# two-layer network of gated dilated attention, neighbourhood attention and convolution

A Trainium2 kernel in raw Bass, and a series of changes to it. Each change is traced through the code, then its result is given.

Each of two layers projects the activations into 29 tiles of 128 x 512, nine of them before the attention loop (PRE) and the rest at one tile per two slots. TensorE forms the weight products from high and low float32r halves in PSUM, and VectorE empties the banks, takes score maxima and turns blocks. ScalarE runs the exponentials, the tanh gates and the PSUM copies of transposed probabilities, while GpSimd adds squares, multiplies the rotary half in zsw and loads weights. SP moves biases, raw weights and value blocks, the latter through the DRAM tensor v_way. There is no automatic scheduler: every engine follows its own program, and counting semaphores such as acc_free, m_ready, t_ready, p_blocks and pv_done order the engines.

## The inputs

The reference program's inputs, by name, type and shape:

~~~text
x: float32 [1, 512, 1024]
norm_g: float32 [2, 1024]
w_in: float32 [2, 1024, 3712]
na_rpb: float32 [2, 4, 15, 31]
conv_w: float32 [2, 31, 384]
conv_b: float32 [2, 384]
conv_ln_g: float32 [2, 384]
conv_ln_b: float32 [2, 384]
pw_w: float32 [2, 384, 384]
pw_b: float32 [2, 384]
w_out: float32 [2, 1024, 1024]
final_g: float32 [1024]
~~~

## The kernel

This version passes the check below. Parts that the changes do not touch are left out, as marked.

~~~python
from contextlib import ExitStack
import numpy as np
import concourse.bass as bass
from concourse import mybir
F32 = mybir.dt.float32
F32R = mybir.dt.float32r
ALU = mybir.AluOpType
ACT = mybir.ActivationFunctionType
P = 128
SEQ = 512
D = 1024
DEPTH = 2
GRID_W = 64
ROWS = SEQ // GRID_W
HD = 64
NA_HEADS, DIL_HEADS = 4, 6
WIN_COLS = 16
PATTERNS = ((128, 1), (512, 4), (2048, 16))
CLASSES = PATTERNS[1][1]
REACH = PATTERNS[0][0] // 2
CONV_CH = 384
TAPS = 31
HALO = TAPS // 2
EPS = 1e-6
NEG = -1e30
KD = D // P
CT = CONV_CH // P
QT = SEQ // P
IN_TILES = [("cb", 0), ("bq", 0), ("ca", 0), ("bk", 0), ("cb", 1), ("ca", 1), ("bq", 1), ("cb", 2), ("bk", 1),
            ("ca", 2), ("bv", 0), ("bq", 2), ("bg", 0),
            ("bk", 2), ("bv", 1), ("bg", 1), ("bv", 2),
            ("aq", 0), ("ak", 0), ("av", 0), ("bg", 2),
            ("aq", 1), ("ak", 1), ("av", 1), ("ag", 0),
            ("ag", 1), ("cg", 0), ("cg", 1), ("cg", 2)]
PART_AT = {"aq": 0, "ak": 256, "av": 512, "ag": 768, "bq": 1024, "bk": 1408, "bv": 1792, "bg": 2176,
           "ca": 2560, "cb": 2944, "cg": 3328}
N_IN = len(IN_TILES)
PRE = 9
N_CH = N_IN + CT + KD
SPL = 5
RAW = 4
AHEAD = SPL - 2
CAST_AHEAD = SPL - 1
RAW_AHEAD = AHEAD + RAW
assert N_CH % SPL == 0
def by_engines(c):
    return c < PRE
PAIRS = 5
DPAIRS = DIL_HEADS // 2
UPP = 8
UNITS = PAIRS * UPP
LAG = 2
PROBS = LAG + 2
SLOTS = UNITS + LAG + 1
DUNITS = DPAIRS * UPP
LOCAL, BATCH = UNITS - DUNITS, 4
Y_OF_PAIR = [2, 3, 4, 0, 1]
K_ORDER = [2, 3, 4, 0, 5, 6, 7, 1]
NAW = 32
NA_LO = [0, 8, 24, 32]
NKEY = ROWS * NAW
BLK = 32
NA_STEP = P // 2
NA_BLOCKS = (SEQ - P) // NA_STEP + 1
PCLS = P // CLASSES
NEAR = 2 * P
DKEY = NEAR + P
NEAR_LO = [min(max(P * b - REACH, 0), SEQ - NEAR) // CLASSES for b in range(QT)]
assert BLK == PCLS and all(d == 1 or d % CLASSES == 0 for _, d in PATTERNS)
BIASES, BIAS_RING, BIAS_AT = UNITS - DUNITS, 6, 14
PREP = 8 + CT * TAPS + 4 * CT
P_G, P_W, P_B = 0, 8, 8 + CT * TAPS
P_LG, P_LB, P_PB = P_B + CT, P_B + 2 * CT, P_B + 3 * CT
TOGETHER = 2
PARTS = [(0, 0, 2), (1, 0, 2), (0, 2, 5), (1, 2, 5), (0, 5, KD), (1, 5, KD), (2, 0, KD // 2), (2, KD // 2, KD)]
FIRST = 3
ON_SCALAR = 1
PARTS_AT = {0: [0], 1: [1], 2: [2, 3], 5: [4, 5], KD: [6, 7]}
X_GROUPS = [(0, 1), (1, 2), (2, 3), (3, 5), (5, 6), (6, 8)]
X_ORDER = [list(range(KD))] + [[2, 3, 4, 0, 5, 6, 1, 7]] * (DEPTH - 1)
WARM = 10
EARLY = RAW_AHEAD
SUMS = [(0, 1, 0), (2, 3, 0), (4, 5, 0), (0, 2, 2), (6, 7, 0), (4, 6, 5), (0, 4, 6)]
COL_HALF, BC_HALF = (5, 2), (6, 3)
X_LATE = 6
W_BEFORE_Y = [1, 2]
LN_SUM, LN_MEAN, LN_COL, LN_BC, LN_SILU = 24, 25, 28, 30, 31
def taps_in(c=None, n=None):
    if c is not None:
        if c < IN_TILES.index(("ca", 0)):
            return 0
        return 3 if c < PRE - 1 else 2
    if n <= UPP // 2:
        return 2
    return 3 if n <= 12 else 4
def unit(n):
    return n // UPP, n % 2, (n % UPP) // 2
def build(nc, xT, w_in, w_pw, w_out, prm, gfin, nabias, lncnt, rope, out):
    with ExitStack() as ctx:
        def sb(name, shape, dt=F32):
            return ctx.enter_context(nc.sbuf_tensor(name, shape, dt))
        def bank(name):
            return ctx.enter_context(nc.psum_tensor(name, [P, SEQ], F32))
        def sem(name):
            return ctx.enter_context(nc.semaphore(name))
# ... lines 106 to 117 left out
        v_way = nc.dram_tensor("v_way", (DEPTH, PAIRS, BLK, P // BLK, CLASSES * NA_BLOCKS * BLK), F32, kind="Internal").ap()
        zc = sb("zc", [P, 2, SEQ])
        ub = sb("ub", [P, CT * (SEQ + 2 * HALO) + SEQ])
        u = ub[:, 0:CT * (SEQ + 2 * HALO)].rearrange("p (j t) -> p j t", j=CT)
        acc2 = ub[:, CT * (SEQ + 2 * HALO):]
        s_hi = sb("s_hi", [P, CT, SEQ], F32R)
        s_lo = sb("s_lo", [P, CT, SEQ], F32R)
        th = sb("th", [P, SEQ])
        prob = sb("prob", [P, PROBS, SEQ])
        pT = sb("pT", [P, 2, QT, SEQ])
        raw = pT[:, :, :, :].rearrange("p r a (b t) -> p (r a b) t", t=P).rearrange("p (r k) t -> p r k t", r=RAW)
        bias = sb("bias", [P, 2, NKEY])
        sq = sb("sq", [P, 2, SEQ])
        zs, zsw = sq[:, 0, :], sq[:, 1, :]
        ssq = sb("ssq", [P, SEQ])
# ... lines 133 to 221 left out
        MISC_COL, MISC_BC = 0, 1
        MISC_MEAN, MISC_LCOL, MISC_LBC = 2, 3, 4
        MISC_L = 5
        PAIRS_BEFORE = [0, 0, 2, 3, 3]
        USES_BEFORE = [2, 2, 3, 5, 5]
        ROPES = 2 * DPAIRS
        ADD_L = (KD - 1) + 2 * (CT - 1)
        LN_ADDS = KD - 1 + CT - 1
        SQ_L = KD + CT
        STEPS = CT * (TAPS + 1)
# ... lines 232 to 238 left out
        def landed(l, c):
            return 16 * sum(not by_engines(d % N_CH) for d in range(c % SPL, N_CH * l + c + 1, SPL))
        def nth(l, c):
            return sum(by_engines(d % N_CH) == by_engines(c) for d in range(N_CH * l + c + 1))
        def nth_split(l, c):
            return nth(l, c) - FIRST
        def part_of(i):
            c, first, end = PARTS[i]
            return c, slice(first, end)
        def part_with(c, k):
            return next(i for i, (d, first, end) in enumerate(PARTS) if d == c and first <= k < end) + 1
        def rows_of(c):
            return CT if N_IN <= c < N_IN + CT else KD
# ... lines 252 to 254 left out
        def gate_at(c):
            return 2 * (c - PRE) + 2
        TH_SEQ = [key for _, _, key in sorted(
            [(LN_SILU + 2 * j, 0, ("ln", j)) for j in range(CT)] +
            [(gate_at(c), 1, t) for c, t in enumerate(IN_TILES) if t[0][1] == "g"])]
        TH_L = len(TH_SEQ)
        Y_OF_GATE = {"ag": 0, "bg": 2, "cg": 5}
        def emptied(l, c):
            return ACC0 + N_CH * l + c + 1
        def x_tile(l, k):
            return emptied(l - 1, N_IN + CT + k)
        def bank_of(c):
            return sc[c % 2] if c in (2, 3) else acc[c % 2]
        def v_tile(g):
            return IN_TILES.index(("bv", g) if g < DPAIRS else ("av", g - DPAIRS))
        def rope_of(c):
            kind, j = IN_TILES[c]
            return 2 * j + (kind == "bk") if kind in ("bq", "bk") else None
        def taps_first(c):
            return c in SUM_AT and rope_of(SUM_AT[c]) == 2
        def sum_at(c):
            return c + (2 if c < PRE else 1)
        SUM_AT = {sum_at(c): c for c, t in enumerate(IN_TILES) if t[0] in ("bq", "bk")}
        def tile_at(n):
            return PRE + n // 2, n % 2 == 1
        ROW_BANKS = [tuple(sc), (acc[0], acc[1], tp, misc)]
        ROW_PARTS = [(0, [0]), (0, [1]), (0, [2]), (0, [3]), (1, [0]), (1, [1]), (1, [2, 3])]
        LAST_PAIR = ROW_PARTS[2]
        LAST = DEPTH - 1
        OUT0 = N_IN + CT
        ROOTS = 2 * DEPTH
        QUADS = P // BLK
        V_STORED = 16 * QUADS
        def v_moves(g):
            return 2 * QUADS if g < DPAIRS else QUADS
        def v_landed(l, g):
            pairs = [(m, p) for m in range(l + 1) for p in range(PAIRS) if p % 2 == g % 2 and (m, p) <= (l, g)]
            return sum(16 * v_moves(p) for _, p in pairs)
        V_STORES = {4: 0, 12: 1, 16: 2, 23: 3, 31: 4}
        V_LOADS = {5: 0, 13: 1, 17: 2, 24: 3, 36: 4}
        X_TILES = [(0, KD // 2), (KD // 2, KD)]
        BY_SP = [QUADS // 2] * (LOCAL // BATCH - 1) + [QUADS - 1]
        P_MOVES = {30 + 4 * q + i: (q, i) for q in range(LOCAL // BATCH) for i in range(QUADS)}
        P_MOVED, P_MOVED_TOO = ([16 * QUADS * n for n in BY_SP], [16 * QUADS * (QUADS - n) for n in BY_SP])
        PV_LOCAL = 39
        X_BLOCKS = {26: 0}
        X_MOVES = {27 + i: (0, i) for i in range(QUADS)}
        X_MOVED = 16 * QUADS * QUADS
        def by_chunk(t):
            return t.rearrange("p (r m t) -> p r m t", r=CLASSES, t=BLK)
        def v_columns(g):
            return CLASSES * NA_BLOCKS * BLK if g < DPAIRS else SEQ
        def by_class(t):
            return t.rearrange("p (r a) -> p r a", r=CLASSES)
        def in_order(t):
            return t.rearrange("p (a r) -> p r a", r=CLASSES)
        def near_block(b, half):
            first, odd = divmod(NEAR_LO[b] + PCLS * half, PCLS)
            return first + (QT if odd else 0)
        def na_block(b, half):
            return ROWS * NA_LO[b] // NA_STEP + 2 * half
        def p_of(n):
            if n < DUNITS:
                return prob[:, n % PROBS, 0:DKEY]
            return prob[:, :, :].rearrange("p r t -> p (r t)")[:, NKEY * (n % BATCH):NKEY * (n % BATCH + 1)]
        def p_turned(q):
            return vs[:, 0:2 * SEQ] if q == 2 else (prob[:, 2:4, :], sq, None, zc)[q][:, :, :].rearrange("p r t -> p (r t)")
        def p_there(q):
            return pT[:, :, :, :].rearrange("p r a t -> p (r a t)")[:, BATCH * NKEY * q:BATCH * NKEY * (q + 1)]
        def x_turned(half):
            first, end = X_TILES[half]
            return x[:, first:end, :].rearrange("p k t -> p (k t)").rearrange("p (i b) -> p i b", i=QUADS)
        def row_x(a, half):
# ... lines 328 to 336 left out
        def _(sp):
            def load(l, c):
                m = nth(l, c) - 1
                if l and c < RAW:
                    sp.wait_ge(tile_done, N_CH * (l - 1) + N_IN + CT + c + 1)
                elif RAW <= m < RAW + FIRST:
                    sp.wait_ge(part_lo, part_with(m - RAW, KD - 1))
                elif m >= RAW + FIRST:
                    sp.wait_ge(lo_ready, m - RAW + 1 - FIRST)
                sp.dma_start(raw[:, m % RAW, :, :], w_in[l, c]).then_inc(raw_in[m % RAW], 16)
            def load_next(l, c):
                f = follows(l, c + RAW_AHEAD)
                if f is not None and by_engines(f[1]):
                    load(*f)
            def load_part(i):
                c, part = part_of(i)
                sp.dma_start(raw[:, c, part, :], w_in[0, c][:, part, :]).then_inc(part_in[i], 16)
            def swap(l, r):
                sp.wait_ge(acc_free, emptied(l, IN_TILES.index(("bk" if r % 2 else "bq", r // 2))))
                for h in range(4):
                    o = 32 * (h ^ 1)
                    sp.dma_start(zsw[32 * h:32 * h + 32, :], zs[o:o + 32, :]).then_inc(swap_in, 16)
            def store_v(l, g):
                sp.wait_ge(v_blocks, PAIRS * l + g + 1)
                for i in range(QUADS):
                    n = v_columns(g)
                    sp.dma_start(v_way[l, g, :, i, 0:n], vB[BLK * i:BLK * (i + 1), 0:n]).then_inc(v_stored, 16)
            def load_v(l, g):
                sp.wait_ge(v_stored, V_STORED * (PAIRS * l + g + 1))
                if PAIRS * l + g >= 2:
                    sp.wait_ge(pv_done, PAIRS * l + max(g - 1, 0))
                for j in range(QUADS):
                    to = v[BLK * j:BLK * (j + 1), g % 2]
# ... lines 370 to 380 left out
            def move_p(l, q, i):
                sp.wait_ge(p_blocks, LOCAL * l + BATCH * (q + 1))
                sp.wait_ge(pv_done, PAIRS * l + DPAIRS)
                for j in range(BY_SP[q]):
                    sp.dma_start(p_there(q)[BLK * j:BLK * (j + 1), NKEY * i:NKEY * (i + 1)],
                                 p_turned(q)[BLK * i:BLK * (i + 1), NKEY * j:NKEY * (j + 1)]).then_inc(p_moved[q], 16)
# ... lines 387 to 392 left out
            def load_bias(l, b):
                m = BIASES * l + b
                if m >= BIAS_RING:
                    used = m - BIAS_RING
                    sp.wait_ge(m_ready, UNITS * (used // BIASES) + DUNITS + used % BIASES + 1)
                sp.dma_start(bias_of(m), nabias[l, b]).then_inc(bias_in[m % BIAS_RING], 16)
            for i, (first, end) in enumerate(X_GROUPS):
                for pt in PARTS_AT.get(first, ()):
                    if pt != ON_SCALAR:
                        load_part(pt)
                sp.dma_start(x[:, first:end, :], xT[:, first:end, :]).then_inc(x_in[i], 16)
            for pt in PARTS_AT[KD]:
                load_part(pt)
            sp.dma_start(cs[:, :, :], rope).then_inc(const_in, 16)
            load(0, 3)
            sp.dma_start(cnt[:, :], lncnt).then_inc(const_in, 16)
            for c in range(RAW, RAW_AHEAD):
                load(0, c)
            for l in range(DEPTH):
                for c in range(PRE):
                    if (r := rope_of(c)) is not None:
                        swap(l, r)
                    load_next(l, c)
                for n in range(UNITS):
                    c, ends = tile_at(n)
                    if ends and (r := rope_of(c)) is not None:
                        swap(l, r)
                    if BIAS_AT <= n < BIAS_AT + BIAS_RING:
                        load_bias(l, n - BIAS_AT)
                    if DUNITS + 2 <= n < DUNITS + 2 + BIASES - BIAS_RING:
                        load_bias(l, n - DUNITS - 2 + BIAS_RING)
                    if n in V_STORES:
                        store_v(l, V_STORES[n])
# ... lines 426 to 451 left out
        def _(pe):
            def products(c, a_hi, a_lo, first=0, end=None, order=None, ready=None, used=None):
                slot, to, K = c % SPL, bank_of(c), rows_of(c)
                end = K if end is None else end
                for i in range(first, end):
                    k = i if order is None else order[i]
                    if ready is not None:
                        pe.wait_ge(ready[0], ready[1] + i + 1)
                    nc.tensor.matmul(to[:, :], w_hi[:, slot, k, :], a_hi[:, k, :], start=i == 0, stop=False)
                    nc.tensor.matmul(to[:, :], w_lo[:, slot, k, :], a_hi[:, k, :], start=False, stop=False)
                    last = nc.tensor.matmul(to[:, :], w_hi[:, slot, k, :], a_lo[:, k, :], start=False, stop=i == K - 1)
                    if i == K - 1:
                        last.then_inc(tile_done, 1)
                    elif used is not None:
                        last.then_inc(used, 1)
            def open_tile(l, c):
                if l == 0 and c < FIRST:
                    pe.wait_ge(part_lo, part_with(c, 0))
                elif by_engines(c):
                    pe.wait_ge(lo_ready, nth_split(l, c))
                else:
                    pe.wait_ge(wlo_in[(N_CH * l + c) % SPL], landed(l, c))
                if c in (2, 3):
                    if l:
                        pe.wait_ge(m_ready, UNITS * l)
                else:
                    pe.wait_ge(acc_free, emptied(l, c - (4 if c in (4, 5) else 2)))
            def in_tile(l, c, first=0, end=KD, ready=None):
                if first == 0:
                    open_tile(l, c)
                elif l == 0 and c < FIRST:
                    pe.wait_ge(part_lo, part_with(c, first))
                products(c, act_hi, act_lo, first, end, order=X_ORDER[l], ready=ready)
# ... lines 485 to 539 left out
            def scores(l, n):
                g, _, b = unit(n)
                if n % UPP == 0:
                    if g < DPAIRS:
                        pe.wait_ge(qk_ready, ROPES * l + 2 * (g + 1))
                    else:
                        pe.wait_ge(acc_free, emptied(l, IN_TILES.index(("ak", g - DPAIRS))))
                if n:
                    pe.wait_ge(m_ready, UNITS * l + n)
                def product(b, r, h, first, end, keys_of):
                    own, rows = slice(HD * h, HD * (h + 1)), slice(BLK * r, BLK * (r + 1))
                    return nc.tensor.matmul(sc[2 * (b % 2) + h][rows, first:end],
                                            queries[own, g % 2, b * P + BLK * r:b * P + BLK * (r + 1)],
                                            keys_of(keys[own, g % 2, :]), start=True, stop=True)
                for b in range(b, b + 2):
                    if g < DPAIRS:
                        def near(t):
                            t = t.rearrange("p (r a) -> p r a", r=CLASSES)[:, :, NEAR_LO[b]:NEAR_LO[b] + 2 * PCLS]
                            return t.rearrange("p r (u a) -> p u r a", u=2)
                        for r in range(CLASSES):
                            for h in range(2):
                                product(b, r, h, 0, NEAR, near)
                        for r in range(CLASSES):
                            for h in range(2):
                                last = product(b, r, h, NEAR, DKEY, lambda t: t[:, P * r:P * (r + 1)])
                                if r == CLASSES - 1:
                                    last.then_inc(s_ready, 1)
                    else:
                        for r in range(QUADS):
                            for h in range(2):
                                last = product(b, r, h, 0, NKEY,
                                               lambda t: t[:, ROWS * NA_LO[b]:ROWS * NA_LO[b] + NKEY])
                                if r == QUADS - 1:
                                    last.then_inc(s_ready, 1)
            def turn(l, n):
                g, h, b = unit(n)
                pe.wait_ge(p_ready, UNITS * l + n + 1)
                if DUNITS * l + n:
                    pe.wait_ge(pt_ready, DUNITS * l + n)
                for i in range(DKEY // P):
                    last = nc.tensor.transpose(tp[:, i * P:(i + 1) * P],
                                               prob[:, n % PROBS, i * P:(i + 1) * P], ident[:, :])
                last.then_inc(t_ready, 1)
            def v_of(g, i, block):
                return v[:, g % 2, i, BLK * block:BLK * (block + 1)]
            def values(l, g):
                if g < DPAIRS:
                    pe.wait_ge(pt_ready, DUNITS * l + UPP * (g + 1))
                else:
                    for q in range(UPP // BATCH * (g - DPAIRS), UPP // BATCH * (g - DPAIRS + 1)):
                        pe.wait_ge(p_moved[q], P_MOVED[q] * (l + 1))
                        pe.wait_ge(p_moved_too[q], P_MOVED_TOO[q] * (l + 1))
                pe.wait_ge(v_moved[g % 2], v_landed(l, g))
                pe.wait_ge(misc_free, MISC_L * l + USES_BEFORE[g])
                if g >= 1:
                    pe.wait_ge(pair_final, PAIRS * l + g)
                if g < DPAIRS:
                    def of_class(t, r):
                        return t.rearrange("p (b r a) -> p r b a", b=QT, r=CLASSES)[:, r]
                    for r in range(CLASSES):
                        for i in range(QUADS):
                            nc.tensor.matmul(of_class(ob[BLK * i:BLK * (i + 1), :], r), v_far[:, g % 2, i, BLK * r:BLK * (r + 1)],
                                             of_class(pT[:, BLK * i // HD, 2, :], r), start=r == 0, stop=False)
                    for b in range(QT):
                        for half in range(2):
                            for i in range(QUADS):
                                last = nc.tensor.matmul(ob[BLK * i:BLK * (i + 1), b * P:(b + 1) * P],
                                                        v_of(g, i, near_block(b, half)),
                                                        pT[:, BLK * i // HD, half, b * P:(b + 1) * P], start=False,
                                                        stop=(b, half) == (QT - 1, 1))
                else:
                    for b in range(QT):
                        there = p_there(UPP // BATCH * (g - DPAIRS) + b // 2).rearrange("p (i u h t) -> p u h i t", i=QUADS,
                                                                                    u=BATCH, t=BLK)
                        for half in range(2):
                            for i in range(QUADS):
                                last = nc.tensor.matmul(ob[BLK * i:BLK * (i + 1), b * P:(b + 1) * P],
                                                        v_of(g, i, na_block(b, half)),
                                                        there[:, 2 * (b % 2) + BLK * i // HD, half],
                                                        start=half == 0, stop=half == 1)
                last.then_inc(pv_done, 1)
            def ln_mean(l):
                take_misc(l, MISC_MEAN)
                pe.wait_ge(add_done, ADD_L * l + LN_ADDS)
                nc.tensor.matmul(misc[:, :], mean_w[:, :], ssq[:, :], start=True, stop=True).then_inc(misc_ready, 1)
            pe.wait_ge(consts, 5)
            for _ in range(WARM):
                nc.tensor.matmul(misc[:, 0:P], ones[:, :], ident[:, :], start=True, stop=True)
            for l in range(DEPTH):
                if l == 0:
                    pe.wait_ge(acc_free, emptied(0, -2))
                    for i in range(KD):
                        first_products(i)
# ... lines 633 to 638 left out
                    if half == BC_HALF[l]:
                        norm_bc(l, MISC_BC, 2 * l + 1)
                scores(l, 0)
                for n in range(SLOTS):
                    if n < UNITS:
                        in_tile(l, tile_at(n)[0], n % 2 * KD // 2, (n % 2 + 1) * KD // 2)
                        if n + 1 < UNITS and (n + 1) % 4 == 0:
                            scores(l, n + 1)
                    else:
                        c = N_IN + n - UNITS
                        open_tile(l, c)
                        pe.wait_ge(slo_ready, CT * (l + 1))
                        products(c, s_hi, s_lo)
                    if n >= UPP + LAG and n % UPP == LAG and n <= DUNITS + LAG:
                        values(l, n // UPP - 1)
                    if n == PV_LOCAL:
                        values(l, DPAIRS)
                    if LAG <= n < DUNITS + LAG:
                        turn(l, n - LAG)
                    if n == LN_MEAN:
                        ln_mean(l)
# ... lines 660 to 682 left out
        def _(act):
            def negate(l, c):
                K = rows_of(c)
# ... lines 686 to 711 left out
            def ln_squares(l, j):
                act.wait_ge(misc_free, MISC_L * l + MISC_MEAN + 1)
                if j >= 2:
                    act.wait_ge(add_done, ADD_L * l + LN_ADDS + 1)
                nc.scalar.activation(sq[:, j % 2, :], y[:, KD - CT + j, :], ACT.Square).then_inc(sq_ready, 1)
            def x_hi(l, i):
                k = X_ORDER[l][i]
                x_there(l, k)
                if l:
                    if i < KD - 1:
                        act.wait_ge(act_used, (KD - 1) * (l - 1) + i + 1)
                    else:
                        act.wait_ge(tile_done, N_CH * l)
                nc.scalar.activation(act_hi[:, k, :], x[:, k, :], ACT.Copy,
                                     scale=par[:, P_G + k:P_G + k + 1]).then_inc(xhi_ready, 1)
            def tanh(l, key, src):
                i = TH_SEQ.index(key)
                act.wait_ge(th_used, TH_L * l + i)
                nc.scalar.activation(th[:, :], src, ACT.Tanh).then_inc(th_ready, 1)
            def exps(l, n):
                act.wait_ge(m_ready, UNITS * l + n + 1)
                nc.scalar.activation(p_of(n), p_of(n), ACT.Exp, scale=-1.0, bias=nmx[:, n % 4:n % 4 + 1],
                                     accum_out=den[:, n % 4:n % 4 + 1]).then_inc(e_ready, 1)
            def norm(l, n):
                act.wait_ge(r_ready, UNITS * l + n + 1)
                nc.scalar.activation(p_of(n), p_of(n), ACT.Copy, scale=rden[:, n % 4:n % 4 + 1]).then_inc(p_ready, 1)
            def empty_turn(l, n):
                g, h, b = unit(n)
                act.wait_ge(t_ready, DUNITS * l + n + 1)
                if n % UPP == 0 and g:
                    act.wait_ge(pv_done, PAIRS * l + g)
                nc.scalar.activation(pT[:, h, 0:DKEY // P, b * P:(b + 1) * P],
                                     tp[:, 0:DKEY].rearrange("p (k t) -> p k t", t=P), ACT.Copy).then_inc(pt_ready, 1)
            def y_hi(l, i):
                k = K_ORDER[i]
                if i == 0:
                    act.wait_ge(tile_done, N_CH * l + N_IN)
                if k >= KD - CT:
                    act.wait_ge(acc_free, emptied(l, N_IN + k - (KD - CT)))
                else:
                    act.wait_ge(pair_final, PAIRS * l + Y_OF_PAIR.index(k) + 1)
                nc.scalar.activation(act_hi[:, k, :], y[:, k, :], ACT.Copy).then_inc(yhi_ready, 1)
            def row_squares(a, half):
                act.wait_ge(row_ready, QT * half + a + 1)
                nc.scalar.activation(y[:, QT * half + a, :], res[:, 2 * a + half, :], ACT.Square,
                                     accum_out=ssum[:, QT * half + a:QT * half + a + 1]).then_inc(row_squared, 1)
            def row_scaled(a):
                act.wait_ge(row_gained, a + 1)
                act.wait_ge(pow_ready, ROOTS + a + 1)
                nc.scalar.activation(res[:, 2 * a, :], res[:, 2 * a, :], ACT.Copy,
# ... lines 762 to 769 left out
            def first_hi(i):
                c, part = part_of(i)
                act.wait_ge(part_in[i], 16)
                nc.scalar.activation(w_hi[:, c, part, :], raw[:, c, part, :], ACT.Copy).then_inc(part_hi, 1)
            for l in range(DEPTH):
                for i in range(KD):
                    for pt in PARTS_AT.get(i, ()) if l == 0 else ():
                        first_hi(pt)
                    if i == 0:
                        act.wait_ge(par_in, 16 * (l + 1))
                    x_hi(l, i)
                if l == 0:
# ... lines 782 to 789 left out
                for c in range(PRE):
                    split_next(l, c)
                    kind, j = IN_TILES[c]
                    if kind == "cb":
                        mid = u[:, j, HALO:HALO + SEQ]
                        act.wait_ge(acc_free, emptied(l, c))
                        nc.scalar.activation(mid, mid, ACT.Tanh).then_inc(cbt_ready, 1)
                for n in range(SLOTS):
                    if LAG < n <= DUNITS + LAG:
                        empty_turn(l, n - LAG - 1)
                    if n < UNITS:
                        exps(l, n)
                    if 0 < n <= UNITS:
                        norm(l, n - 1)
# ... lines 804 to 812 left out
                    if phase == 0 and 0 < j <= CT:
                        j -= 1
                        act.wait_ge(th_used, TH_L * l + TH_SEQ.index(("ln", j)) + 1)
                        nc.scalar.activation(s_hi[:, j, :], y[:, KD - CT + j, :], ACT.Copy).then_inc(shi_ready, 1)
                    j, phase = divmod(n - LN_SILU, 2)
                    if phase == 0 and 0 <= j < CT:
                        act.wait_ge(hn_ready, CT * (l + 1))
                        tanh(l, ("ln", j), y[:, KD - CT + j, :])
                    if n and n % 2 == 0 and n <= UNITS:
                        c = tile_at(n - 1)[0]
                        kind, j = IN_TILES[c]
                        if kind in Y_OF_GATE:
                            act.wait_ge(acc_free, emptied(l, c))
                            tanh(l, (kind, j), y[:, Y_OF_GATE[kind] + j, :])
                    if n >= UNITS:
                        y_hi(l, n - UNITS)
                for i in range(SLOTS - UNITS, KD):
                    y_hi(l, i)
                    if i == KD - 2:
                        for c in range(N_IN + CT - 1, N_IN + CT + W_BEFORE_Y[l]):
                            split_next(l, c)
# ... lines 834 to 847 left out
        def _(pool):
            def load_hi(l, c):
                src, K = chunk_src(l, c)
                if N_CH * l + c >= SPL:
                    pool.wait_ge(tile_done, N_CH * l + c - SPL + 1)
                pool.dma_start(w_hi[:, c % SPL, 0:K, :], src).then_inc(whi_in[c % SPL], 16)
            def load_lo(l, c):
                src, K = chunk_src(l, c)
                pool.wait_ge(neg_ready, nth(l, c))
                pool.dma_start(w_lo[:, c % SPL, 0:K, :], src, accum_op=ALU.add).then_inc(wlo_in[c % SPL], 16)
            def hi_next(l, c):
                f = follows(l, c + CAST_AHEAD)
# ... lines 860 to 865 left out
            def add_squares(l, k, base=0):
                sqs, adds = (SQ_L * l, ADD_L * l) if base == 0 else (SQ_L * l + KD, ADD_L * l + LN_ADDS)
                pool.wait_ge(sq_ready, sqs + k + 1)
                if k >= 2:
                    pool.wait_ge(add_done, adds + k - 1)
                a = sq[:, 0, :] if k == 1 else ssq[:, :]
                nc.gpsimd.tensor_tensor(ssq[:, :], a, sq[:, k % 2, :], ALU.add).then_inc(add_done, 1)
            def root(l, k):
                pool.wait_ge(misc_free, MISC_L * l + k + 1)
                nc.gpsimd.tensor_tensor(rcol[:, :], col[:, :], nhalf[:, :], ALU.pow).then_inc(pow_ready, 1)
            def rotate(l, r):
                pool.wait_ge(swap_in, 64 * (ROPES * l + r + 1))
                nc.gpsimd.tensor_tensor(zsw, zsw, cs[:, 1, :], ALU.mult).then_inc(t2_ready, 1)
            def move_p(l, q, i):
                pool.wait_ge(p_blocks, LOCAL * l + BATCH * (q + 1))
                pool.wait_ge(pv_done, PAIRS * l + DPAIRS)
                for j in range(BY_SP[q], QUADS):
                    pool.dma_start(p_there(q)[BLK * j:BLK * (j + 1), NKEY * i:NKEY * (i + 1)],
                                   p_turned(q)[BLK * i:BLK * (i + 1), NKEY * j:NKEY * (j + 1)]).then_inc(p_moved_too[q], 16)
            nc.gpsimd.memset(ident[:, :], 0.0).then_inc(consts, 1)
            nc.gpsimd.memset(ones[:, :], 1.0).then_inc(consts, 1)
            nc.gpsimd.memset(mean_w[:, :], 1.0 / CONV_CH).then_inc(consts, 1)
            nc.gpsimd.memset(nhalf[:, :], -0.5).then_inc(consts, 1)
            pool.wait_ge(consts, 4)
            nc.gpsimd.affine_select(out=ident[:, :], in_=ident[:, :], compare_op=ALU.not_equal, fill=1.0, base=0,
                                    pattern=[[-1, P]], channel_multiplier=1).then_inc(consts, 1)
            for l in range(DEPTH):
                if l == 0:
                    pool.wait_ge(const_in, 32)
                else:
                    add_squares(l, KD - 1)
# ... lines 897 to 932 left out
            for a in range(QT):
                pool.wait_ge(row_col, a + 1)
                nc.gpsimd.tensor_tensor(rcol[:, a:a + 1], col[:, a:a + 1], nhalf[:, a:a + 1], ALU.pow)\
                    .then_inc(pow_ready, 1)
        @block.vector
        def _(dve):
            own = [0]
            def step(ins):
                own[0] += 1
                ins.then_inc(dve_own, 1)
                dve.wait_ge(dve_own, own[0])
            def column(l, k, width):
                dve.wait_ge(misc_ready, MISC_L * l + k + 1)
                sums = misc[:, :].rearrange("p (a t) -> p a t", a=QT)[:, :, 0]
                nc.vector.tensor_scalar(col[:, :], sums, 1.0 / width, EPS, ALU.mult, ALU.add).then_inc(misc_free, 1)
            def take_factor(l):
                dve.wait_ge(misc_ready, MISC_L * l + MISC_BC + 1)
                nc.vector.tensor_copy(rstd[:, :], misc[:, :])
                nc.vector.tensor_copy(by_class(rstd_c[:, :]), in_order(misc[:, :])).then_inc(misc_free, 1)
                dve.wait_ge(misc_free, MISC_L * l + MISC_BC + 1)
            def scaled(dst, c, factor):
                return nc.vector.scalar_tensor_tensor(out=dst, in0=bank_of(c)[:, :], scalar=factor, in1=rstd[:, :],
                                                      op0=ALU.mult, op1=ALU.mult)
            def scaled_by_column(dst, c, factor):
                def view(a):
                    return a.rearrange("p (r c) -> p c r", c=GRID_W)
                return nc.vector.scalar_tensor_tensor(out=dst.rearrange("p (c r) -> p c r", c=GRID_W),
                                                      in0=view(bank_of(c)[:, :]), scalar=factor, in1=view(rstd[:, :]),
                                                      op0=ALU.mult, op1=ALU.mult)
            def scaled_by_class(dst, c, factor):
                return nc.vector.scalar_tensor_tensor(out=by_class(dst), in0=in_order(bank_of(c)[:, :]), scalar=factor,
                                                      in1=by_class(rstd_c[:, :]), op0=ALU.mult, op1=ALU.mult)
            def empty_tile(l, c):
                kind, j = IN_TILES[c]
                dve.wait_ge(tile_done, N_CH * l + c + 1)
                if kind == "cb":
                    scaled(u[:, j, HALO:HALO + SEQ], c, 0.5).then_inc(acc_free, 1)
                elif kind == "ca":
                    half = y[:, KD - CT + j, :]
                    scaled(half, c, 0.5).then_inc(acc_free, 1)
                    dve.wait_ge(acc_free, emptied(l, c))
                    dve.wait_ge(cbt_ready, CT * l + j + 1)
                    mid = u[:, j, HALO:HALO + SEQ]
                    nc.vector.scalar_tensor_tensor(out=mid, in0=mid, scalar=1.0, in1=half, op0=ALU.add,
                                                   op1=ALU.mult).then_inc(u_ready, 1)
                elif kind in ("bq", "bk"):
                    scaled_by_class(zs, c, HD ** -0.5 if kind == "bq" else 1.0).then_inc(acc_free, 1)
                    dve.wait_ge(acc_free, emptied(l, c))
                    is_k = kind == "bk"
                    if j or l:
                        dve.wait_ge(qk_ready, ROPES * l + 2 * j - 1 + is_k)
                    nc.vector.tensor_tensor(zc[:, int(is_k), :], zs, cs[:, 0, :], ALU.mult).then_inc(dve_own, 1)
                    own[0] += 1
                elif kind in ("bv", "av"):
# ... lines 987 to 1033 left out
            def conv_taps(l, first, count):
                for i in range(first, min(first + count, STEPS)):
# ... lines 1036 to 1050 left out
                    else:
                        a = y[:, KD - CT + j, :]
                        ins = nc.vector.tensor_tensor(a, a, acc2[:, :], ALU.add)
                    ins.then_inc(conv_step, 1)
            def maxima(l, n):
                g, h, b = unit(n)
                dve.wait_ge(s_ready, UNITS * l + n + 1)
                if PROBS <= n < DUNITS + PROBS:
                    dve.wait_ge(t_ready, DUNITS * l + n - PROBS + 1)
                elif n >= PROBS:
                    dve.wait_ge(p_blocks, LOCAL * l + n - PROBS - DUNITS + 1)
                if g < DPAIRS:
                    w, add = DKEY, cnt[:, DKEY * b:DKEY * (b + 1)]
                else:
                    w, m = NKEY, BIASES * l + n - DUNITS
                    dve.wait_ge(bias_in[m % BIAS_RING], 16 * (m // BIAS_RING + 1))
                    add = bias_of(m)
                nc.vector.tensor_tensor_reduce(out=p_of(n), in0=sc[n % 4][:, 0:w], in1=add, scale=-1.0,
                                               scalar=3e38, op0=ALU.add, op1=ALU.min,
                                               accum_out=nmx[:, n % 4:n % 4 + 1]).then_inc(m_ready, 1)
            def turn_p(l, n):
                dve.wait_ge(p_ready, UNITS * l + n + 1)
                q, u = divmod(n - DUNITS, BATCH)
                if n == DUNITS:
                    dve.wait_ge(t_ready, DUNITS * (l + 1))
                if u == 0 and q == 2:
                    dve.wait_ge(v_stored, V_STORED * PAIRS * (l + 1))
                to = p_turned(q).rearrange("p (j u h t) -> p u h j t", j=QUADS, u=BATCH, t=BLK)[:, u]
                nc.vector.transpose(to, p_of(n).rearrange("p (h j t) -> p h j t", j=QUADS, t=BLK)).then_inc(p_blocks, 1)
            def reciprocal(l, n):
                dve.wait_ge(e_ready, UNITS * l + n + 1)
                nc.vector.reciprocal(rden[:, n % 4:n % 4 + 1], den[:, n % 4:n % 4 + 1]).then_inc(r_ready, 1)
            def silu(l, key, t):
                dve.wait_ge(th_ready, TH_L * l + TH_SEQ.index(key) + 1)
                nc.vector.scalar_tensor_tensor(out=t, in0=th[:, :], scalar=1.0, in1=t, op0=ALU.add,
                                               op1=ALU.mult).then_inc(th_used, 1)
            def gated(l, g):
                dve.wait_ge(pv_done, PAIRS * l + g + 1)
                gate = ("bg", g) if g < DPAIRS else ("ag", g - DPAIRS)
                dve.wait_ge(th_used, TH_L * l + TH_SEQ.index(gate) + 1)
                t = y[:, Y_OF_PAIR[g], :]
                if g < DPAIRS:
                    t = t.rearrange("p (b a r) -> p b a r", b=QT, r=CLASSES)
                    o = ob[:, :].rearrange("p (b r a) -> p b a r", b=QT, r=CLASSES)
                    ins = nc.vector.tensor_tensor(t, o, t, ALU.mult)
                else:
                    t = t.rearrange("p (r b c) -> p r b c", b=QT, r=ROWS)
                    o = ob[:, :].rearrange("p (b r c) -> p r b c", b=QT, r=ROWS)
                    ins = nc.vector.tensor_tensor(t, o, t, ALU.mult)
                ins.then_inc(pair_final, 1)
# ... lines 1101 to 1151 left out
            for l in range(DEPTH):
# ... lines 1153 to 1186 left out
                for n in range(SLOTS):
                    if n < UNITS and n % 2 == 0:
                        maxima(l, n)
                        maxima(l, n + 1)
                    if 0 < n <= UNITS:
                        reciprocal(l, n - 1)
                    if DUNITS + LAG <= n <= UNITS:
                        turn_p(l, n - LAG)
                    if n > UPP + LAG and n % UPP == LAG + 1 and n <= DUNITS + LAG + 1:
                        gated(l, n // UPP - 1)
                    if n == PV_LOCAL + 1:
                        turn_p(l, UNITS - 1)
                        gated(l, DPAIRS)
                    j, phase = divmod(n - LN_SILU, 2)
# ... lines 1201 to 1311 left out
def rope_table():
# ... lines 1313 to 1315 left out
    out = np.stack([np.tile(cos, (4, 1)), np.concatenate([-sin, sin, -sin, sin])], 1)
    out = out.reshape(P, 2, SEQ // CLASSES, CLASSES).transpose(0, 1, 3, 2).reshape(P, 2, SEQ)
    return np.ascontiguousarray(out.astype(np.float32))
def na_bias(rpb):
# ... lines 1320 to 1330 left out
    L = rpb.shape[0]
    full = full.reshape(L, NA_HEADS // 2, 2, QT, P, NKEY).transpose(0, 1, 3, 2, 4, 5)
    return np.ascontiguousarray(full.reshape(L, 2 * UPP, P, NKEY))
def kernel(x, norm_g, w_in, na_rpb, conv_w, conv_b, conv_ln_g, conv_ln_b, pw_w, pw_b, w_out, final_g):
# ... lines 1335 to 1338 left out
    def tiles(a):
        return a.reshape(DEPTH, -1, P).transpose(0, 2, 1)
# ... lines 1341 to 1355 left out
    aps = [nc.dram_tensor(k, a.shape, mybir.dt.from_np(a.dtype), kind="ExternalInput").ap() for k, a in arrays.items()]
    aps.append(nc.dram_tensor("out", (QT, P, D), F32, kind="ExternalOutput").ap())
# ... lines 1358 to 1361 left out
~~~

## The check

Each version is built for the chip and then run in the instruction-level simulator with its race detector on. The run must end, and the outputs must be finite and agree with the reference within bounds. A version can fail by a data race (a PSUM bank conflict among them), a semaphore race, a deadlock, NaN or inf, wrong values, a read of memory that it has not written, or a refusal by the build. The simulator fills memory that was never written with NaN and refuses most reads of bytes that still belong to an earlier tile.

## Change 1, to the kernel above

~~~diff
--- before.py
+++ after.py
@@ -27,7 +27,7 @@
 CT = CONV_CH // P
 QT = SEQ // P
 IN_TILES = [("cb", 0), ("bq", 0), ("ca", 0), ("bk", 0), ("cb", 1), ("ca", 1), ("bq", 1), ("cb", 2), ("bk", 1),
-            ("ca", 2), ("bv", 0), ("bq", 2), ("bg", 0),
+            ("bv", 0), ("ca", 2), ("bq", 2), ("bg", 0),
             ("bk", 2), ("bv", 1), ("bg", 1), ("bv", 2),
             ("aq", 0), ("ak", 0), ("av", 0), ("bg", 2),
             ("aq", 1), ("ak", 1), ("av", 1), ("ag", 0),
@@ -290,8 +290,8 @@
         def v_landed(l, g):
             pairs = [(m, p) for m in range(l + 1) for p in range(PAIRS) if p % 2 == g % 2 and (m, p) <= (l, g)]
             return sum(16 * v_moves(p) for _, p in pairs)
-        V_STORES = {4: 0, 12: 1, 16: 2, 23: 3, 31: 4}
-        V_LOADS = {5: 0, 13: 1, 17: 2, 24: 3, 36: 4}
+        V_STORES = {2: 0, 12: 1, 16: 2, 23: 3, 31: 4}
+        V_LOADS = {3: 0, 13: 1, 17: 2, 24: 3, 36: 4}
         X_TILES = [(0, KD // 2), (KD // 2, KD)]
         BY_SP = [QUADS // 2] * (LOCAL // BATCH - 1) + [QUADS - 1]
         P_MOVES = {30 + 4 * q + i: (q, i) for q in range(LOCAL // BATCH) for i in range(QUADS)}
@@ -351,11 +351,6 @@
             def load_part(i):
                 c, part = part_of(i)
                 sp.dma_start(raw[:, c, part, :], w_in[0, c][:, part, :]).then_inc(part_in[i], 16)
-            def swap(l, r):
-                sp.wait_ge(acc_free, emptied(l, IN_TILES.index(("bk" if r % 2 else "bq", r // 2))))
-                for h in range(4):
-                    o = 32 * (h ^ 1)
-                    sp.dma_start(zsw[32 * h:32 * h + 32, :], zs[o:o + 32, :]).then_inc(swap_in, 16)
             def store_v(l, g):
                 sp.wait_ge(v_blocks, PAIRS * l + g + 1)
                 for i in range(QUADS):
@@ -410,13 +405,8 @@
                 load(0, c)
             for l in range(DEPTH):
                 for c in range(PRE):
-                    if (r := rope_of(c)) is not None:
-                        swap(l, r)
                     load_next(l, c)
                 for n in range(UNITS):
-                    c, ends = tile_at(n)
-                    if ends and (r := rope_of(c)) is not None:
-                        swap(l, r)
                     if BIAS_AT <= n < BIAS_AT + BIAS_RING:
                         load_bias(l, n - BIAS_AT)
                     if DUNITS + 2 <= n < DUNITS + 2 + BIASES - BIAS_RING:
@@ -732,6 +722,12 @@
                 act.wait_ge(m_ready, UNITS * l + n + 1)
                 nc.scalar.activation(p_of(n), p_of(n), ACT.Exp, scale=-1.0, bias=nmx[:, n % 4:n % 4 + 1],
                                      accum_out=den[:, n % 4:n % 4 + 1]).then_inc(e_ready, 1)
+            def swap(l, r, first=0, end=QUADS):
+                if first == 0:
+                    act.wait_ge(acc_free, emptied(l, IN_TILES.index(("bk" if r % 2 else "bq", r // 2))))
+                for h in range(first, end):
+                    o = BLK * (h ^ 1)
+                    nc.scalar.activation(zsw[BLK * h:BLK * (h + 1), :], zs[o:o + BLK, :], ACT.Copy).then_inc(swap_in, 1)
             def norm(l, n):
                 act.wait_ge(r_ready, UNITS * l + n + 1)
                 nc.scalar.activation(p_of(n), p_of(n), ACT.Copy, scale=rden[:, n % 4:n % 4 + 1]).then_inc(p_ready, 1)
@@ -794,6 +790,8 @@
                         mid = u[:, j, HALO:HALO + SEQ]
                         act.wait_ge(acc_free, emptied(l, c))
                         nc.scalar.activation(mid, mid, ACT.Tanh).then_inc(cbt_ready, 1)
+                    if (r := rope_of(c)) is not None:
+                        swap(l, r)
                 for n in range(SLOTS):
                     if LAG < n <= DUNITS + LAG:
                         empty_turn(l, n - LAG - 1)
@@ -824,6 +822,8 @@
                         if kind in Y_OF_GATE:
                             act.wait_ge(acc_free, emptied(l, c))
                             tanh(l, (kind, j), y[:, Y_OF_GATE[kind] + j, :])
+                    if 0 < n < UNITS and (r := rope_of(tile_at(n - 1 - n % 2)[0])) is not None:
+                        swap(l, r, *((QUADS // 2, QUADS) if n % 2 else (0, QUADS // 2)))
                     if n >= UNITS:
                         y_hi(l, n - UNITS)
                 for i in range(SLOTS - UNITS, KD):
@@ -874,7 +874,7 @@
                 pool.wait_ge(misc_free, MISC_L * l + k + 1)
                 nc.gpsimd.tensor_tensor(rcol[:, :], col[:, :], nhalf[:, :], ALU.pow).then_inc(pow_ready, 1)
             def rotate(l, r):
-                pool.wait_ge(swap_in, 64 * (ROPES * l + r + 1))
+                pool.wait_ge(swap_in, QUADS * (ROPES * l + r + 1))
                 nc.gpsimd.tensor_tensor(zsw, zsw, cs[:, 1, :], ALU.mult).then_inc(t2_ready, 1)
             def move_p(l, q, i):
                 pool.wait_ge(p_blocks, LOCAL * l + BATCH * (q + 1))
~~~

The change turns swap from SP transfers into ScalarE copies, each adding 1 to swap_in, and moves ("bv", 0) with its store and load earlier. Two things are to be checked: whether the PRE loop and the slot loop together issue each rope tile's four copies exactly once per layer, and whether zsw has no pending reader when those copies overwrite it.

`tile_at(n)` returns `PRE + n // 2`, and the slot loop calls it with `n - 1 - n % 2` from n = 1 on. The PRE loop has by then swapped tiles 1, 3, 6 and 8 whole, 16 increments in layer 0. At n = 1 the argument is -1, floor division gives -1, and the tile is 8, `("bk", 1)`, with r = 3. So `swap(0, 3, 2, 4)` copies rows 64 to 127 again, and tile 8 gets six copies.

`rotate(0, 3)` on GpSimd waits for `QUADS * (ROPES * l + r + 1)` = 16, which the first sixteen copies meet, and then multiplies zsw in place. With first = 2, `swap` skips its only wait. Ahead of it, `exps` and `norm` wait on units 0 and 1, whose scores need only qk_ready = 2, that is r = 0 and 1; SUM_AT puts tile 8's sum at tile 10.

The extra writes and the multiply therefore touch zsw unordered: a data race that can replace the product with raw values. The surplus would also let `rotate(0, 4)`, waiting for 20, start after two copies, but r = 3 comes first.

Verdict: it fails with a data race.

Result: the version failed with a data race.

~~~text
RaceCondition: Single-core race (core 0)
READ(sq) without proper synchronization with prior op WRITE(sq) which is Activation instruction #60, but this READ is only synchronized with Activation instructions through #57.
Prior Instruction I-4003 : ACT Activation out=[dt.float32@sq_set+66048:[[1024, 32], [1, 512]]] in=[dt.float32@sq_set+98304:[[1024, 32], [1, 512]], 0, 1, 0] func=ActivationFunctionType.Copy  update:S[swap_in]++1
Current Instruction I-4849 :  PL TensorTensor wait:S[swap_in]>=16 out=[dt.float32@sq_set+512:[[1024, 128], [1, 512]]] in=[dt.float32@sq_set+512:[[1024, 128], [1, 512]], dt.float32@cs_set+512:[[1024, 128], [1, 512]]] op=AluOpType.mult  update:S[t2_ready]++1
~~~

## Change 2, to the kernel above

~~~diff
--- before.py
+++ after.py
@@ -27,7 +27,7 @@
 CT = CONV_CH // P
 QT = SEQ // P
 IN_TILES = [("cb", 0), ("bq", 0), ("ca", 0), ("bk", 0), ("cb", 1), ("ca", 1), ("bq", 1), ("cb", 2), ("bk", 1),
-            ("ca", 2), ("bv", 0), ("bq", 2), ("bg", 0),
+            ("bv", 0), ("ca", 2), ("bq", 2), ("bg", 0),
             ("bk", 2), ("bv", 1), ("bg", 1), ("bv", 2),
             ("aq", 0), ("ak", 0), ("av", 0), ("bg", 2),
             ("aq", 1), ("ak", 1), ("av", 1), ("ag", 0),
@@ -290,8 +290,8 @@
         def v_landed(l, g):
             pairs = [(m, p) for m in range(l + 1) for p in range(PAIRS) if p % 2 == g % 2 and (m, p) <= (l, g)]
             return sum(16 * v_moves(p) for _, p in pairs)
-        V_STORES = {4: 0, 12: 1, 16: 2, 23: 3, 31: 4}
-        V_LOADS = {5: 0, 13: 1, 17: 2, 24: 3, 36: 4}
+        V_STORES = {2: 0, 12: 1, 16: 2, 23: 3, 31: 4}
+        V_LOADS = {3: 0, 13: 1, 17: 2, 24: 3, 36: 4}
         X_TILES = [(0, KD // 2), (KD // 2, KD)]
         BY_SP = [QUADS // 2] * (LOCAL // BATCH - 1) + [QUADS - 1]
         P_MOVES = {30 + 4 * q + i: (q, i) for q in range(LOCAL // BATCH) for i in range(QUADS)}
@@ -351,11 +351,6 @@
             def load_part(i):
                 c, part = part_of(i)
                 sp.dma_start(raw[:, c, part, :], w_in[0, c][:, part, :]).then_inc(part_in[i], 16)
-            def swap(l, r):
-                sp.wait_ge(acc_free, emptied(l, IN_TILES.index(("bk" if r % 2 else "bq", r // 2))))
-                for h in range(4):
-                    o = 32 * (h ^ 1)
-                    sp.dma_start(zsw[32 * h:32 * h + 32, :], zs[o:o + 32, :]).then_inc(swap_in, 16)
             def store_v(l, g):
                 sp.wait_ge(v_blocks, PAIRS * l + g + 1)
                 for i in range(QUADS):
@@ -410,13 +405,8 @@
                 load(0, c)
             for l in range(DEPTH):
                 for c in range(PRE):
-                    if (r := rope_of(c)) is not None:
-                        swap(l, r)
                     load_next(l, c)
                 for n in range(UNITS):
-                    c, ends = tile_at(n)
-                    if ends and (r := rope_of(c)) is not None:
-                        swap(l, r)
                     if BIAS_AT <= n < BIAS_AT + BIAS_RING:
                         load_bias(l, n - BIAS_AT)
                     if DUNITS + 2 <= n < DUNITS + 2 + BIASES - BIAS_RING:
@@ -732,6 +722,14 @@
                 act.wait_ge(m_ready, UNITS * l + n + 1)
                 nc.scalar.activation(p_of(n), p_of(n), ACT.Exp, scale=-1.0, bias=nmx[:, n % 4:n % 4 + 1],
                                      accum_out=den[:, n % 4:n % 4 + 1]).then_inc(e_ready, 1)
+            def swap(l, r, first=0, end=QUADS):
+                if first == 0:
+                    act.wait_ge(acc_free, emptied(l, IN_TILES.index(("bk" if r % 2 else "bq", r // 2))))
+                for h in range(first, end):
+                    o = BLK * (h ^ 1)
+                    ins = nc.scalar.activation(zsw[BLK * h:BLK * (h + 1), :], zs[o:o + BLK, :], ACT.Copy)
+                if end == QUADS:
+                    ins.then_inc(swap_in, 1)
             def norm(l, n):
                 act.wait_ge(r_ready, UNITS * l + n + 1)
                 nc.scalar.activation(p_of(n), p_of(n), ACT.Copy, scale=rden[:, n % 4:n % 4 + 1]).then_inc(p_ready, 1)
@@ -794,6 +792,8 @@
                         mid = u[:, j, HALO:HALO + SEQ]
                         act.wait_ge(acc_free, emptied(l, c))
                         nc.scalar.activation(mid, mid, ACT.Tanh).then_inc(cbt_ready, 1)
+                    if (r := rope_of(c)) is not None:
+                        swap(l, r)
                 for n in range(SLOTS):
                     if LAG < n <= DUNITS + LAG:
                         empty_turn(l, n - LAG - 1)
@@ -824,6 +824,8 @@
                         if kind in Y_OF_GATE:
                             act.wait_ge(acc_free, emptied(l, c))
                             tanh(l, (kind, j), y[:, Y_OF_GATE[kind] + j, :])
+                    if 1 < n < UNITS and (r := rope_of(tile_at(n - 1 - n % 2)[0])) is not None:
+                        swap(l, r, *((QUADS // 2, QUADS) if n % 2 else (0, QUADS // 2)))
                     if n >= UNITS:
                         y_hi(l, n - UNITS)
                 for i in range(SLOTS - UNITS, KD):
@@ -874,7 +876,7 @@
                 pool.wait_ge(misc_free, MISC_L * l + k + 1)
                 nc.gpsimd.tensor_tensor(rcol[:, :], col[:, :], nhalf[:, :], ALU.pow).then_inc(pow_ready, 1)
             def rotate(l, r):
-                pool.wait_ge(swap_in, 64 * (ROPES * l + r + 1))
+                pool.wait_ge(swap_in, ROPES * l + r + 1)
                 nc.gpsimd.tensor_tensor(zsw, zsw, cs[:, 1, :], ALU.mult).then_inc(t2_ready, 1)
             def move_p(l, q, i):
                 pool.wait_ge(p_blocks, LOCAL * l + BATCH * (q + 1))
~~~

The change turns swap from SP transfers into ScalarE copies with one swap_in increment per rope tile, and moves ("bv", 0) with its store and load earlier. Two things are to be checked: whether the increment on the last copy reaches rotate only after all four copies have landed in zsw, and whether the two loops swap each rope tile exactly once per layer.

`swap` keeps its latest instruction in `ins`, and `if end == QUADS:` puts `ins.then_inc(swap_in, 1)` on the copy h = 3; a call with (0, 2) adds nothing. The four copies of a tile enter ScalarE's queue as h = 0, 1, 2, 3, each 512 elements long, also where two slots share them. The Trainium skill's page "PSUM — Partial Sum Buffer" calls that queue strict FIFO and lets an attached increment fire on completion. The fourth completion thus stands behind the other three, and `rotate`, waiting for `ROPES * l + r + 1`, sees one count per finished tile.

The PRE loop meets rope tiles at c = 1, 3, 6 and 8, giving r = 0 to 3, each whole. In the slot loop `1 < n` starts at n = 2, whose `tile_at(1)` is tile 9. Tile 11, `("bq", 2)`, falls to n = 6 and 7; tile 13, `("bk", 2)`, to n = 10 and 11. Even n copies h = 0 and 1, odd n copies h = 2 and 3. That makes six swaps and six increments per layer, matching ROPES = 6.

Verdict: it passes the check.

Result: the version passed the check.

## Change 3, to the kernel above

~~~diff
--- before.py
+++ after.py
@@ -290,8 +290,8 @@
         def v_landed(l, g):
             pairs = [(m, p) for m in range(l + 1) for p in range(PAIRS) if p % 2 == g % 2 and (m, p) <= (l, g)]
             return sum(16 * v_moves(p) for _, p in pairs)
-        V_STORES = {4: 0, 12: 1, 16: 2, 23: 3, 31: 4}
-        V_LOADS = {5: 0, 13: 1, 17: 2, 24: 3, 36: 4}
+        V_STORES = {2: 0, 12: 1, 16: 2, 23: 3, 31: 4}
+        V_LOADS = {3: 0, 13: 1, 17: 2, 24: 3, 36: 4}
         X_TILES = [(0, KD // 2), (KD // 2, KD)]
         BY_SP = [QUADS // 2] * (LOCAL // BATCH - 1) + [QUADS - 1]
         P_MOVES = {30 + 4 * q + i: (q, i) for q in range(LOCAL // BATCH) for i in range(QUADS)}
~~~

The change issues the store and the load of pair 0's values two slots earlier on SP and leaves the tile order as it is. Two things are to be checked: whether v_blocks can reach store_v's count without any SP command queued behind that wait, and whether load_v writes v only after the previous layer's values have finished reading it.

`v_tile(0)` is 10, and TensorE finishes tile 10 in slot 3. Its weights come from GpSimd, since `by_engines(10)` is false. `store_v(l, 0)` waits in SP's slot 2 for v_blocks of 5l + 1, pair 0's blocks. SP has issued the swaps of r = 0 to 3 in its PRE loop by then. Behind the wait stand the swaps of tiles 11 and 13, at n = 5 and 9, whose sums SUM_AT places at tiles 12 and 14. Biases follow from n = 14 for units 24 and up. Tile 10 needs none of these, and the swap of tile 11 itself waits until tile 11 is emptied.

`load_v(l, 0)` writes `v[..., 0]` after v_stored of 64 * (5l + 1), its own stores. In layer 0 nothing has read v, and the guard `PAIRS * l + g >= 2` is false. In layer 1 it waits for pv_done >= 5. `values` attaches one increment to its last matmul, and the Trainium skill's page "TensorE: Matmul & The Clock Gate" says matmuls complete in program order. Five counts mean all of layer 0's value products have read v.

Verdict: it passes the check.

Result: the version passed the check.
